# Tail of the expert phase: placement and early load of the last down-projection weights, order of the final PE work, and the final-norm squares

A Trainium2 kernel in raw Bass, reviewed for correctness before it was run.

## The reference

~~~python
import jax, jax.numpy as jnp
from jax import lax
import numpy as np
D_MODEL = 1024
BATCH = 1
SEQ = 256
DEPTH = 1
DEC_BATCH = 8
DEC_SEQ = 1
PAST_LEN = 1024
PAGE_SIZE = 128
R_HEADS = 4
R_DK = 128
R_DV = 256
R_CHUNK = 128
A_HEADS = 8
A_DH = 128
MOBA_BLOCK = 256
MOBA_TOPK = 3
Q_CHUNK = 64
ROPE_THETA = 10000.0
N_GROUPS = 4
EXPERTS_PER_GROUP = 8
N_EXPERTS = N_GROUPS * EXPERTS_PER_GROUP
D_EXPERT = 256
TOP_K_INNER = 2
EPS = 1e-6
R_QK_W = R_HEADS * R_DK
R_V_W = R_HEADS * R_DV
A_W = A_HEADS * A_DH
D_IN = 2 * R_QK_W + 2 * R_V_W + 3 * A_W + 2 * D_MODEL
kernel_name = 'retention_moba_hier_moe_step'
def rmsnorm(x, g):
    xf = x.astype(jnp.float32)
    y = xf * lax.rsqrt(jnp.mean(xf * xf, axis=-1, keepdims=True) + EPS)
    return (y * g.astype(jnp.float32)).astype(x.dtype)
def rope(x, pos):
    half = x.shape[-1] // 2
    inv = ROPE_THETA ** (-jnp.arange(half, dtype=jnp.float32) / half)
    ang = pos.astype(jnp.float32)[:, None] * inv[None, :]
    cos = jnp.cos(ang)[None, :, None, :]
    sin = jnp.sin(ang)[None, :, None, :]
    xf = x.astype(jnp.float32)
    x1, x2 = xf[..., :half], xf[..., half:]
    return jnp.concatenate([x1 * cos - x2 * sin, x2 * cos + x1 * sin], axis=-1).astype(x.dtype)
def project(h, w_in):
    z = jnp.einsum('bld,de->ble', h, w_in)
    sizes = (R_QK_W, R_QK_W, R_V_W, R_V_W, A_W, A_W, A_W, D_MODEL, D_MODEL)
    points = [sum(sizes[:i]) for i in range(1, len(sizes))]
    return jnp.split(z, points, axis=-1)
def retention_log_decay():
    return jnp.log(1.0 - 2.0 ** (-5.0 - jnp.arange(R_HEADS, dtype=jnp.float32)))
def retention_chunk(s, qkv):
    q, k, v = qkv
    L = q.shape[1]
    ld = retention_log_decay()
    i = jnp.arange(L, dtype=jnp.float32)
    diff = i[:, None] - i[None, :]
    dmask = jnp.where(diff >= 0, jnp.exp(ld[:, None, None] * jnp.maximum(diff, 0.0)), 0.0)
    qf, kf, vf = q.astype(jnp.float32), k.astype(jnp.float32), v.astype(jnp.float32)
    scores = jnp.einsum('bihd,bjhd->bhij', qf, kf) * dmask[None]
    inner = jnp.einsum('bhij,bjhe->bihe', scores, vf)
    cross = jnp.einsum('bihd,bhde->bihe', qf, s) * jnp.exp(ld[None, None, :, None] * (i + 1.0)[None, :, None, None])
    k_dec = kf * jnp.exp(ld[None, None, :, None] * (L - 1.0 - i)[None, :, None, None])
    s_new = s * jnp.exp(ld * L)[None, :, None, None] + jnp.einsum('bjhd,bjhe->bhde', k_dec, vf)
    return s_new, inner + cross
def retention(q, k, v, s0, chunk):
    B, L = q.shape[:2]
    nc = L // chunk
    def chunks(t):
        return t.reshape(B, nc, chunk, *t.shape[2:]).swapaxes(0, 1)
    s_fin, o = lax.scan(retention_chunk, s0, (chunks(q), chunks(k), chunks(v)))
    return s_fin, o.swapaxes(0, 1).reshape(B, L, R_HEADS, R_DV)
def retention_output(o, g):
    B, L = o.shape[:2]
    mu = jnp.mean(o, axis=-1, keepdims=True)
    var = jnp.mean(jnp.square(o - mu), axis=-1, keepdims=True)
    y = ((o - mu) * lax.rsqrt(var + EPS)).reshape(B, L, R_V_W)
    return (jax.nn.silu(g.astype(jnp.float32)) * y).astype(g.dtype)
def to_blocks(t):
    B, T, H, dh = t.shape
    nb = -(-T // MOBA_BLOCK)
    t = jnp.pad(t, ((0, 0), (0, nb * MOBA_BLOCK - T), (0, 0), (0, 0)))
    return t.reshape(B, nb, MOBA_BLOCK, H, dh).transpose(0, 3, 1, 2, 4)
def gather_blocks(blocks, idx):
    return jax.vmap(jax.vmap(lambda t, i: t[i]))(blocks, idx)
def moba_attend(q, kb, vb, kmean, q_pos):
    nb = kb.shape[2]
    own = q_pos // MOBA_BLOCK
    qf = q.astype(jnp.float32)
    gate = jnp.einsum('bhqd,bhnd->bhqn', qf, kmean)
    past = jnp.arange(nb)[None, :] < own[:, None]
    gate = jnp.where(past[None, None], gate, -jnp.inf)
    gval, gidx = lax.top_k(gate, min(MOBA_TOPK, nb))
    own_b = jnp.broadcast_to(own[None, None, :, None], gidx.shape[:-1] + (1,)).astype(gidx.dtype)
    idx = jnp.concatenate([gidx, own_b], axis=-1)
    ok = jnp.concatenate([jnp.isfinite(gval), jnp.ones(own_b.shape, dtype=bool)], axis=-1)
    kg = gather_blocks(kb, idx).astype(jnp.float32)
    vg = gather_blocks(vb, idx).astype(jnp.float32)
    key_pos = idx[..., None] * MOBA_BLOCK + jnp.arange(MOBA_BLOCK)
    mask = ok[..., None] & (key_pos <= q_pos[None, None, :, None, None])
    s = jnp.einsum('bhqd,bhqnkd->bhqnk', qf, kg)
    s = jnp.where(mask, s, -jnp.inf)
    sh = s.shape
    p = jax.nn.softmax(s.reshape(sh[:3] + (-1,)), axis=-1).reshape(sh)
    return jnp.einsum('bhqnk,bhqnkd->bhqd', p, vg).astype(q.dtype)
def moba(q, k_all, v_all, q_pos, q_chunk):
    B, L, H, dh = q.shape
    kb = to_blocks(k_all)
    vb = to_blocks(v_all)
    kmean = jnp.mean(kb.astype(jnp.float32), axis=3)
    nq = L // q_chunk
    qc = q.reshape(B, nq, q_chunk, H, dh).transpose(1, 0, 3, 2, 4)
    pc = q_pos.reshape(nq, q_chunk)
    o = lax.map(lambda a: moba_attend(a[0], kb, vb, kmean, a[1]), (qc, pc))
    return o.transpose(1, 0, 3, 2, 4).reshape(B, L, H * dh)
def token_mixers(h, pos, s0, k_past, v_past, r_chunk, q_chunk, w_in, w_ret_o, w_att_o, w_o):
    B, L, _ = h.shape
    rq, rk, rv, rg, aq, ak, av, gr, ga = project(h, w_in)
    rq = rope(rq.reshape(B, L, R_HEADS, R_DK), pos) * (R_DK ** -0.5)
    rk = rope(rk.reshape(B, L, R_HEADS, R_DK), pos)
    rv = rv.reshape(B, L, R_HEADS, R_DV)
    r_state, r_out = retention(rq, rk, rv, s0, r_chunk)
    ret = retention_output(r_out, rg)
    aq = rope(aq.reshape(B, L, A_HEADS, A_DH), pos) * (A_DH ** -0.5)
    ak = rope(ak.reshape(B, L, A_HEADS, A_DH), pos)
    av = av.reshape(B, L, A_HEADS, A_DH)
    if k_past is None:
        k_all, v_all = ak, av
    else:
        k_all = jnp.concatenate([k_past, ak.astype(k_past.dtype)], axis=1)
        v_all = jnp.concatenate([v_past, av.astype(v_past.dtype)], axis=1)
    att = moba(aq, k_all, v_all, pos, q_chunk)
    r = jnp.einsum('ble,ed->bld', ret, w_ret_o)
    a = jnp.einsum('ble,ed->bld', att, w_att_o)
    merged = jax.nn.sigmoid(gr) * r + jax.nn.sigmoid(ga) * a
    return jnp.einsum('bld,de->ble', merged, w_o), ak, av, r_state
def hier_moe(h, w_rg, b_rg, w_re, b_re, w_gate, w_up, w_down):
    glog = jnp.einsum('bld,dg->blg', h, w_rg).astype(jnp.float32) + b_rg.astype(jnp.float32)
    gprob = jax.nn.softmax(glog, axis=-1)
    g_idx = jnp.argmax(glog, axis=-1)
    g_w = jnp.max(gprob, axis=-1)
    elog = jnp.einsum('bld,dge->blge', h, w_re).astype(jnp.float32) + b_re.astype(jnp.float32)
    elog_sel = jnp.einsum('blge,blg->ble', elog, jax.nn.one_hot(g_idx, N_GROUPS, dtype=jnp.float32))
    ev, ei = lax.top_k(elog_sel, TOP_K_INNER)
    ew = jax.nn.softmax(ev, axis=-1)
    flat = g_idx[..., None] * EXPERTS_PER_GROUP + ei
    combine = jnp.sum(jax.nn.one_hot(flat, N_EXPERTS, dtype=jnp.float32) * (g_w[..., None] * ew)[..., None], axis=-2)
    a = jnp.einsum('bld,edf->blef', h, w_gate)
    u = jnp.einsum('bld,edf->blef', h, w_up)
    act = jax.nn.silu(a) * u * combine.astype(h.dtype)[..., None]
    return jnp.einsum('blef,efd->bld', act, w_down)
def setup_inputs(seed: int = 0) -> dict:
    key = jax.random.key(seed)
    ks = jax.random.split(key, 20)
    n_pages = PAST_LEN // PAGE_SIZE
    n_used = DEC_BATCH * n_pages
    n_pool = (n_used * 5 + 3) // 4
    perm = jax.random.permutation(ks[0], n_pool)
    page_table = perm[:n_used].reshape(DEC_BATCH, n_pages).astype(jnp.int32)
    f32 = jnp.float32
    nrm = lambda k, shape, s: jax.random.normal(k, shape, f32) * s
    return {
        'x_prompt': nrm(ks[1], (BATCH, SEQ, D_MODEL), 1.0),
        'x_sample': nrm(ks[2], (DEC_BATCH, DEC_SEQ, D_MODEL), 1.0),
        'cache_k': nrm(ks[3], (DEPTH, n_pool, PAGE_SIZE, A_HEADS, A_DH), 1.0),
        'cache_v': nrm(ks[4], (DEPTH, n_pool, PAGE_SIZE, A_HEADS, A_DH), 1.0),
        'state_ret': nrm(ks[5], (DEPTH, DEC_BATCH, R_HEADS, R_DK, R_DV), 0.1),
        'page_table': page_table,
        'norm_mix': 1.0 + nrm(ks[6], (DEPTH, D_MODEL), 0.02),
        'w_in': nrm(ks[7], (DEPTH, D_MODEL, D_IN), D_MODEL ** -0.5),
        'w_ret_o': nrm(ks[8], (DEPTH, R_V_W, D_MODEL), R_V_W ** -0.5),
        'w_att_o': nrm(ks[9], (DEPTH, A_W, D_MODEL), A_W ** -0.5),
        'w_o': nrm(ks[10], (DEPTH, D_MODEL, D_MODEL), D_MODEL ** -0.5),
        'norm_ffn': 1.0 + nrm(ks[11], (DEPTH, D_MODEL), 0.02),
        'w_router_group': nrm(ks[12], (DEPTH, D_MODEL, N_GROUPS), D_MODEL ** -0.5),
        'b_router_group': nrm(ks[13], (DEPTH, N_GROUPS), 0.01),
        'w_router_expert': nrm(ks[14], (DEPTH, D_MODEL, N_GROUPS, EXPERTS_PER_GROUP), D_MODEL ** -0.5),
        'b_router_expert': nrm(ks[15], (DEPTH, N_GROUPS, EXPERTS_PER_GROUP), 0.01),
        'w_gate': nrm(ks[16], (DEPTH, N_EXPERTS, D_MODEL, D_EXPERT), D_MODEL ** -0.5),
        'w_up': nrm(ks[17], (DEPTH, N_EXPERTS, D_MODEL, D_EXPERT), D_MODEL ** -0.5),
        'w_down': nrm(ks[18], (DEPTH, N_EXPERTS, D_EXPERT, D_MODEL), D_EXPERT ** -0.5),
        'norm_final': 1.0 + nrm(ks[19], (D_MODEL,), 0.02),
    }
def reference(x_prompt, x_sample, cache_k, cache_v, state_ret, page_table, norm_mix, w_in, w_ret_o,
              w_att_o, w_o, norm_ffn, w_router_group, b_router_group, w_router_expert, b_router_expert,
              w_gate, w_up, w_down, norm_final):
    B, S, _ = x_prompt.shape
    DB, DS, _ = x_sample.shape
    past_len = page_table.shape[1] * PAGE_SIZE
    pos_p = jnp.arange(S, dtype=jnp.int32)
    pos_s = past_len + jnp.arange(DS, dtype=jnp.int32)
    yp, ys = x_prompt, x_sample
    kp_l, vp_l, rp_l, ks_l, vs_l, rs_l = [], [], [], [], [], []
    for l in range(DEPTH):
        hp = rmsnorm(yp, norm_mix[l])
        s0 = jnp.zeros((B, R_HEADS, R_DK, R_DV), jnp.float32)
        mp, kp, vp, rp = token_mixers(hp, pos_p, s0, None, None, R_CHUNK, Q_CHUNK,
                                      w_in[l], w_ret_o[l], w_att_o[l], w_o[l])
        yp = yp + mp
        yp = yp + hier_moe(rmsnorm(yp, norm_ffn[l]), w_router_group[l], b_router_group[l],
                           w_router_expert[l], b_router_expert[l], w_gate[l], w_up[l], w_down[l])
        k_past = cache_k[l][page_table].reshape(DB, past_len, A_HEADS, A_DH)
        v_past = cache_v[l][page_table].reshape(DB, past_len, A_HEADS, A_DH)
        hs = rmsnorm(ys, norm_mix[l])
        ms, kn, vn, rn = token_mixers(hs, pos_s, state_ret[l].astype(jnp.float32), k_past, v_past, DS, DS,
                                      w_in[l], w_ret_o[l], w_att_o[l], w_o[l])
        ys = ys + ms
        ys = ys + hier_moe(rmsnorm(ys, norm_ffn[l]), w_router_group[l], b_router_group[l],
                           w_router_expert[l], b_router_expert[l], w_gate[l], w_up[l], w_down[l])
        kp_l.append(kp)
        vp_l.append(vp)
        rp_l.append(rp.astype(x_prompt.dtype))
        ks_l.append(kn.astype(cache_k.dtype))
        vs_l.append(vn.astype(cache_v.dtype))
        rs_l.append(rn.astype(state_ret.dtype))
    y_prompt = rmsnorm(yp, norm_final)
    y_sample = rmsnorm(ys, norm_final)
    k_prompt = jnp.stack(kp_l)
    v_prompt = jnp.stack(vp_l)
    ret_prompt = jnp.stack(rp_l)
    k_sample = jnp.stack(ks_l)
    v_sample = jnp.stack(vs_l)
    ret_sample = jnp.stack(rs_l)
    return (y_prompt, y_sample, k_prompt, v_prompt, ret_prompt, k_sample, v_sample, ret_sample)
_drawn_inputs = setup_inputs
def setup_inputs(seed=0):
    import zlib
    import numpy as np
    out = dict(_drawn_inputs(seed))
    spreads = {}
    factors = {'b_router_group': 8.0, 'b_router_expert': 5.99, 'norm_final': 2.826}
    for name, (base, spread) in spreads.items():
        noise = np.random.default_rng([zlib.crc32(name.encode()), seed]).standard_normal(out[name].shape)
        drawn = base * np.exp(spread * noise) if base else spread * noise
        out[name] = __import__('jax').numpy.asarray(drawn.astype(out[name].dtype))
    for name, factor in factors.items():
        out[name] = (out[name] * factor).astype(out[name].dtype)
    return out
~~~

## The kernel before

This version passed the check below.

Parts that the change does not touch are left out, as marked.

~~~python
from contextlib import ExitStack
import numpy as np
import concourse.bass as bass
from concourse import mybir
from concourse.alu_op_type import AluOpType as ALU
ACT = mybir.ActivationFunctionType
AX = mybir.AxisListType
F32 = mybir.dt.float32
I32 = mybir.dt.int32
P = 128
DM = 1024
KT = DM // P
S = 256
NB = 8
T = S + NB
RH, RDV = 4, 256
AH, DH = 8, 128
PAST = 1024
NPG = PAST // P
NPOOL = 80
G, EPG = 4, 8
NE = G * EPG
DE = 256
FB = DE // P
CAP = 32
TILES = P // CAP
NPAIR = NE // 2
NQUAD = NE // 4
ADD_AT = {(q, half): 4 * q + 6 + half + 2 * (q == 0) for q in range(NQUAD - 1) for half in range(2)}
EDGES = (T - 1) // CAP
XT = (2 * T) // (CAP + 1)
NT = NE + XT
BIG = 1.0e30
NOWHERE = 4096
SETS = 7
EPS = 1e-6
TOPK = 3
ROWS = (P, P, NB)
_WIDTHS = [("ident", P), ("ones", P), ("upper", P), ("causal", 3 * P), ("rmask", RH * P), ("rdec", RH * P),
# ... lines 40 to 45 left out
CW = _at
def shape_constants():
# ... lines 48 to 60 left out
    put("rdec", np.tile(np.exp(ld[:, None] * (i + 1)).reshape(1, -1), (P, 1)))
# ... lines 62 to 67 left out
    put("edge", np.tile(CAP * np.arange(1, EDGES + 1) - 0.5, (P, 1)))
    put("slot", np.tile(np.arange(CAP), (P, 1)))
    put("order", np.tile(64 - np.arange(NE), (P, 1)))
    put("val", i[:, None] + np.array([[T * k + P * t - NOWHERE for k in range(2) for t in range(3)]]))
    put("tile", np.tile(np.arange(XT), (P, 1)))
    put("diag", np.tile(np.eye(NB).reshape(1, -1), (P, 1)))
    put("own", np.tile(np.eye(AH), (NB, 1)), NB * AH)
    n, m = np.meshgrid(np.arange(4), np.arange(4), indexing="ij")
    put("before", np.tile((m < n).reshape(1, -1), (P, 1)))
    put("after", np.tile((m > n).reshape(1, -1), (P, 1)))
    put("spread", np.repeat(np.eye(NB), AH, 1), NB)
    return c
LD = [float(np.log(1.0 - 2.0 ** (-5.0 - h))) for h in range(RH)]
RING = 6
UC = 256
N_IN = 8192 // UC
N_ATT, N_RET, N_GATE = 12, 12, 8
N_O = DM // UC
N_V = NB * NPG // 2
V_SOON = 4
KRING = 4
# ... lines 89 to 96 left out
UNITS = unit_order()
AT = {u: i for i, u in enumerate(UNITS)}
U_MOE = len(UNITS)
# ... lines 100 to 117 left out
M_ROWS = 40
ROTATED = [*range(16), *range(24, 32)]
ROW_JOBS = [*range(24), *range(28, M_ROWS)]
N_ROWS = len(ROW_JOBS)
def row_jobs(m):
    return [(j, q) for j, q in enumerate(ROW_JOBS) if q + (2 if q in ROTATED else 1) == m]
SAMPLE_OUT_AT = (51, 52, 53, 54, 56, 57, 59, 60)
SAMPLE_AT = (49, 50, 52, 53, 55, 56, 58, 59)
def build(nc, x_prompt, x_sample, cache_k, cache_v, state_ret, page_table, norm_mix, w_in, w_ret_o, w_att_o,
# ... lines 127 to 129 left out
    with ctx:
        def sb(name, shape, dt=F32):
            return ctx.enter_context(nc.sbuf_tensor(name, shape, dt))
        def pb(name, shape):
            return ctx.enter_context(nc.psum_tensor(name, shape, F32))
        def sem(name):
            return ctx.enter_context(nc.semaphore(name))
        q_rows = nc.dram_tensor("q_rows", [NB, DM], F32, kind="Internal").ap()
        v_rows = nc.dram_tensor("v_rows", [NB, DM], F32, kind="Internal").ap()
        h2_rows = nc.dram_tensor("h2_rows", [T, DM], F32, kind="Internal").ap()
# ... lines 140 to 181 left out
        mT = hT
        heads = lambda ap: ap.rearrange("p (h e) -> p h e", h=RH)
        stt = [heads(xs[:, i, :]) for i in range(3)]
        qmask = zflat[:, 16 * T:16 * T + RH * NB * 32].rearrange("p (h b c) -> p h b c", h=RH, b=NB)
        ydec = zflat[:, 16 * T + RH * NB * 32:16 * T + RH * NB * 32 + RDV]
        zr = zret[:, :, :].rearrange("p a b -> p (a b)")
        sc64 = zr[0:64, 0:PAST]
        vo = zr[:, 0:512]
        part = lambda ap, at, n: [ap[:, at + T * k:at + T * (k + 1)] for k in range(n)]
        qT = part(headT[:, 0, :], 0, AH)
        kT = part(headT[:, 1, :], 0, 5) + part(zflat, 0, 3)
# ... lines 193 to 204 left out
        v_soon = [kall[:, 0:2048], kall[:, 2048:4096], zdec_all[:, 0:2048], zdec_all[:, 2048:4096]]
        xg = [rows_b[2 * CAP * i:2 * CAP * (i + 1), :] for i in range(2)]
        ysb = rows_a
        scores_f = scores[:, :, :].rearrange("p a b -> p (a b)")
        gate_up_w = [None, None] + [w.rearrange("p (a c) -> p a c", a=2) for w in (kall[:, 0:4096], zdec_all[:, :], zr[:, 0:4096])]
        gate_up_w += [headT[:, :, 0:2048], zflat[:, 0:4096].rearrange("p (a c) -> p a c", a=2)]
        down_w = [None, None, zflat[:, 4096:6144], hT[:, :, :].rearrange("p a b -> p (a b)")[:, 0:2048],
                  scr[:, 0:2048], qb_all[:, :, :].rearrange("p a b -> p (a b)"), cst[:, COL["causal"][0]:COL["causal"][0] + 2048]]
        for i in range(2):
            g = (U_MOE + 3 * i) % RING
            gate_up_w[i] = ring_all[:, g:g + 2, :]
            down_w[i] = ring[(g + 2) % RING]
        xgT = [gain[:, 512 * i:512 * (i + 1)] for i in range(2)]
        acT = [scores_f[:, 256 * i:256 * (i + 1)] for i in range(2)]
        hid = [qdT[:, 64 * i:64 * (i + 1)] for i in range(2)]
        pick = [t[:, :].rearrange("p (t c) -> p t c", t=3) for t in (sm, pT)]
        pickT = zt
        h2n = (gain, rows_a, rows_b)
        fbuf = [ring[i][:, 0:DM] for i in range(4)]
        fsam, fsq = ring[4][0:NB, 0:DM], ring[4][0:NB, DM:2 * DM]
        qrow, krow = zdec[:, 0:DM], zdec[:, DM:2 * DM]
        gst = sb("gst", [P, 2, 24])
        tidx_i = sb("tidx_i", [P, NT], I32)
        tcol = sb("tcol", [P, 2], I32)
        texp_i = sb("texp_i", [1, XT + 1], I32)
# ... lines 230 to 252 left out
        assert r_at[0] <= 2048
        zps = [pb(f"zps{i}", [P, 512]) for i in range(2)]
        nps = [pb(f"nps{i}", [P, 512]) for i in range(2)]
        bps = pb("bps", [P, 1024])
        mps = pb("mps", [P, 1024])
# ... lines 258 to 266 left out
        k_in = [sem(f"k_in{i}") for i in range(KRING)]
        v_used, page_done, dve, acts = map(sem, ("v_used", "page_done", "dve_chain", "act_chain"))
        h_ready, hT_ps, hT_done = map(sem, ("h_ready", "hT_ps", "hT_done"))
        z_ready, zt_done, n_ready, n_done = map(sem, ("z_ready", "zt_done", "n_ready", "n_done"))
        z_free = [sem(f"z_free{i}") for i in range(2)]
        rope_done, pchain = map(sem, ("rope_done", "pool_chain"))
        q_out, v_out = map(sem, ("q_rows_out", "v_rows_out"))
        qb_in = [sem(f"qb_in{i}") for i in range(2)]
        vb_in = [[sem(f"vb_in{i}{c}") for c in range(2)] for i in range(2)]
        out_done = sem("out_done")
        a_S, a_P, a_PT, a_PTc, a_O, a_Oc, a_mx, a_ex = map(sem, (
            "a_S", "a_P", "a_PT", "a_PTc", "a_O", "a_Oc", "a_mx", "a_ex"))
        r_B, r_Bc, r_Bs, r_qd, r_C, r_fin, r_N, r_X, r_Xc, r_silu, r_st = map(sem, (
            "r_B", "r_Bc", "r_Bs", "r_qd", "r_C", "r_fin", "r_N", "r_X", "r_Xc", "r_silu", "r_st"))
        r_root = sem("r_root")
        d_S, d_O, d_mul, d_N, d_X, d_Xc, d_qm = map(sem, (
            "d_S", "d_O", "d_mul", "d_N", "d_X", "d_Xc", "d_qm"))
        st_in = [sem(f"st_in{i}") for i in range(3)]
        st_out = [sem(f"st_out{i}") for i in range(3)]
        f_S, f_mx, f_ex, f_P, f_PT, f_PTc, f_att, f_new, f_nT = map(sem, (
            "f_S", "f_mx", "f_ex", "f_P", "f_PT", "f_PTc", "f_att", "f_new", "f_nT"))
        m_done, h2_out, pw_zero, f_vo, f_own = map(sem, ("m_done", "h2_out", "pw_zero", "f_vo", "f_own"))
        x_T, x_Tc, y_T, wr_done, l_T, l_Tc, t_log, h2_root = map(sem, (
            "x_T", "x_T_copied", "y_T", "router_scaled", "logits_T", "logits_T_copied", "t_log", "h2_root"))
        y_sq, t_oh, t_pos, t_lhs, t_idx, t_e2 = map(sem, (
            "y_square", "t_oh", "t_pos", "t_lhs", "t_idx", "t_e2"))
        t_exp, t_tabs = map(sem, (
            "t_exp", "t_tabs"))
        x_in2 = [sem(f"xg_in{i}") for i in range(2)]
        e_T, e_Tc, e_GU, e_sg, e_ac, e_H, e_Hc, e_D, e_Dc = map(sem, (
            "e_T", "e_Tc", "e_GU", "e_sg", "e_ac", "e_H", "e_Hc", "e_D", "e_Dc"))
        e_pick, e_pickT, e_pickTc, e_S, e_Sc, e_C = map(sem, ("e_pick", "e_pickT", "e_pickTc", "e_S", "e_Sc", "e_C"))
        gu_in = [sem(f"gate_up_in{i}") for i in range(SETS)]
        d_in = [sem(f"down_in{i}") for i in range(SETS)]
        o_w, d_last, past_wait = map(sem, ("o_w", "down_last", "past_wait"))
        o_x = [sem(f"o_x{t}") for t in range(3)]
        f_sq, f_gained, f_root, e_selx = map(sem, ("final_square", "final_gained", "final_root", "e_selx"))
        fgain = sem("fgain")
        block = ctx.enter_context(nc.Block())
        @block.sync
        def _(sp):
            for t in range(2):
                sp.dma_start(xs[:, t, :], x_prompt[0, P * t:P * (t + 1), :]).then_inc(s_x, 16)
            sp.dma_start(xs[0:NB, 2, :], x_sample.rearrange("b s d -> (b s) d")).then_inc(s_x, 16)
            sp.dma_start(ptab[:, :], page_table.rearrange("b n -> (b n)").rearrange("(o n) -> o n", o=1)).then_inc(s_tab, 16)
            def slot_free(n):
                if n < RING:
                    return
                kind, j = UNITS[n - RING]
                if kind == "v":
                    sp.wait_ge(v_used, j + 1)
                else:
                    sp.wait_ge(z_ready, 2 * (j + 1 + {"in": 0, "ret_o": N_IN, "att_o": N_IN + N_O, "w_o": N_IN + 2 * N_O}[kind]))
            def unit(n, out, src):
                slot_free(n)
                sp.dma_start(out, src).then_inc(slot_in[n % RING], 16)
            def col_unit(n, w, c, inner):
                src = w.rearrange("(p k) c -> p k c", k=KT) if inner else w.rearrange("(k p) c -> p k c", p=P)
                unit(n, ring[n % RING][:, :].rearrange("p (k c) -> p k c", k=KT), src[:, :, c:c + UC])
            def key_page(p):
# ... lines 327 to 402 left out
            def next_down(e):
                sp.wait_ge(e_D, 2 * ((e - SETS) // 4 + 1))
                down_in(e % SETS, e)
            downs = SETS
            for e in range(SETS, NE):
                sp.wait_ge(e_GU, e + 1 - SETS)
                gate_up_in(e % SETS, e)
                while downs <= min(e - (4 if e < 16 else 2), NE - 5):
                    next_down(downs)
                    downs += 1
            for e in range(downs, NE - 4):
                next_down(e)
            sp.wait_ge(e_D, 2 * ((NE - 1 - SETS) // 4 + 1))
            for half, signals in enumerate((d_in, None)):
                for e in range(NE - 4, NE):
                    sp.dma_start(down_w[e % SETS].rearrange("p (f n) -> p f n", f=FB)[:, :, 512 * half:512 * (half + 1)],
                                 w_down[0, bass.ds(e, 1), :, 512 * half:512 * (half + 1)].rearrange("o (f p) n -> p (o f) n", p=P)
                                 ).then_inc(signals[e % SETS] if signals else d_last, 16)
            sp.wait_ge(t_exp, 1)
            extra = sp.value_load(texp_i[0:1, XT:XT + 1], min_val=0, max_val=XT)
            with sp.If(extra > 0):
                with sp.Fori(0, XT // 2) as j:
                    for a in range(2):
                        ex = sp.value_load(texp_i[0:1, bass.ds(j * 2 + a, 1)], min_val=0, max_val=NE - 1)
                        sp.wait_ge(e_GU, j * 2 + (NE + a - 1))
                        gate_up_in(a, ex)
                        sp.wait_ge(e_D, j * 4 + (2 * NQUAD + 2 * a))
                        down_in(a, ex)
                sp.wait_ge(e_GU, NE + XT)
            sp.wait_ge(e_GU, NE)
            sp.dma_start(gain[:, :], norm_final.rearrange("(o d) -> o d", o=1).partition_broadcast(P)
                         .rearrange("p o d -> p (o d)")).then_inc(fgain, 16)
            for n, t in enumerate((0, 1)):
                sp.wait_ge(o_x[t], 1)
                sp.dma_start(y_prompt[0, P * t:P * (t + 1), :], fbuf[2 + t]).then_inc(o_w, 16)
            sp.wait_ge(o_w, 48)
        @block.gpsimd
        def _(pool):
# ... lines 441 to 515 left out
            with pool.If(extra > 0):
                with pool.Fori(0, XT) as j:
# ... lines 518 to 521 left out
                    gather(0, xg[0][0:CAP, :], tcol[0:CAP, 0:1])
                pool.wait_ge(e_Sc, 2 * NQUAD + 2 * XT)
            pool.wait_ge(e_Sc, 2 * NQUAD)
            pool.wait_ge(fgain, 16)
            pool.tensor_tensor(fbuf[1][0:NB, :], xs[0:NB, 2, :], gain[0:NB, :], ALU.mult).then_inc(f_gained, 1)
            pool.wait_ge(out_done, 16 * 6)
            for i in range(3):
                pool.wait_ge(st_out[i], 16 * len(range(i, NB, 3)))
        @block.scalar
        def _(act):
# ... lines 532 to 534 left out
            def load_x():
                for t in range(2):
                    act.dma_start(xs[:, t, :], x_prompt[0, P * t:P * (t + 1), :]).then_inc(s_x, 16)
                act.dma_start(xs[0:NB, 2, :], x_sample.rearrange("b s d -> (b s) d")).then_inc(s_x, 16)
            chain = [0]
            def link(ins):
# ... lines 541 to 545 left out
            act.wait_ge(s_x, 48)
            act.activation(qb[0][:, :], xs[:, 1, :], ACT.Square, accum_out=st[:, 13:14]).then_inc(h_sq, 1)
            act.wait_ge(s_gT, 16)
            for k in range(KT):
                act.wait_ge(hT_ps, k + 1)
                act.activation(hT[:, k, :], (zps + nps)[k % 4][:, 0:T], ACT.Copy, scale=gT[:, k:k + 1]).then_inc(hT_done, 1)
            act.dma_start(wr[:, :, 0:G], w_rg[0].rearrange("(k p) g -> p k g", p=P)).then_inc(s_router_in, 16)
            act.dma_start(fcol[:, :], norm_ffn.rearrange("o (k p) -> p (o k)", p=P), allow_slow_non_contiguous=True).then_inc(s_router_in, 16)
# ... lines 554 to 594 left out
            def attention(s):
# ... lines 596 to 602 left out
                if k == 1:
                    if h < AH:
                        act.wait_ge(a_mx, h + 1)
                        for t, (lo, hi) in enumerate(((0, 128), (128, 384))):
                            act.activation(sm[:, lo:hi], sm[:, lo:hi], ACT.Exp, bias=st[:, t:t + 1],
                                           accum_out=st[:, 2 + t:3 + t]).then_inc(a_ex, 1)
                    if h >= 1:
                        act.wait_ge(a_O, h)
# ... lines 611 to 628 left out
            for m in range(2 * N_IN):
# ... lines 630 to 636 left out
                elif m < 48:
                    copy(retT[:, m - 40, :], zps[m % 2][:, 0:T]).then_inc(zt_done, 1)
                else:
                    act.activation(sigT[:, m - 48, :], zps[m % 2][:, 0:T], ACT.Sigmoid).then_inc(z_free[m % 2], 1)
                if m % 2 == 1 and m // 2 + RING < N_IN:
                    next_weights(m // 2 + RING)
# ... lines 643 to 654 left out
            act.wait_ge(f_mx, 1)
            act.activation(sc64, sc64, ACT.Exp, bias=sm64[:, 2:3], accum_out=sm64[:, 3:4]).then_inc(f_ex, 1)
            act.activation(sm64[:, 4:5], sm64[:, 1:2], ACT.Exp, bias=sm64[:, 2:3]).then_inc(f_ex, 1)
            act.wait_ge(f_PT, 1)
# ... lines 659 to 665 left out
            for k in range(KT):
                act.wait_ge(x_T, k + 1)
                copy(xT[:, k, :], zps[k % 2][:, 0:T]).then_inc(x_Tc, 1)
            act.wait_ge(r_st, 16 * RH)
            act.wait_ge(v_used, N_V)
            copy(vo, nps[0][:, :]).then_inc(f_vo, 1)
            for k in range(8):
                m, q = 80 + k, N_ROWS + k
                act.wait_ge(z_ready, m + 1)
                act.wait_ge(n_ready, q - 1)
                if k >= 2:
                    act.wait_ge(y_T, k - 1)
                copy(zt[m % 2][:, :], zps[m % 2][:, 0:T]).then_inc(zt_done, 1)
                if k == 6:
                    act.wait_ge(n_done, 2 * (N_ROWS + 6))
                    for t in (0, 2):
                        act.activation(h2n[t][0:ROWS[t], 0:768], xs[0:ROWS[t], t, 0:768], ACT.Square,
                                       accum_out=st[0:ROWS[t], 6 + t:7 + t]).then_inc(y_sq, 1)
            act.wait_ge(l_T, 1)
            copy(lgs[:, :], bps[0:G + NE, 0:T]).then_inc(l_Tc, 1)
# ... lines 686 to 691 left out
            def silu(par, n):
                act.wait_ge(e_GU, n)
                act.activation(hid[par], nps[par][:, 0:64], ACT.Silu).then_inc(e_sg, 1)
            def h_copy(par, q, i, n, used):
                act.wait_ge(e_H, n)
                if used is not None:
                    act.wait_ge(e_D, used)
                copy(acT[q % 2][:, 64 * i:64 * (i + 1)], nps[par][:, 256:256 + FB * CAP]).then_inc(e_Hc, 1)
            def y_copy(bank, rows, half, n):
                act.wait_ge(e_D, n)
                copy(ysb[rows, 512 * half:512 * (half + 1)], bank[rows, :]).then_inc(e_Dc, 1)
            def pick_copy(q, rows, n):
                act.wait_ge(e_pickT, n)
                copy(pickT[q % 2][0:rows, :], zps[0][0:rows, 0:T]).then_inc(e_pickTc, 1)
            for e in range(NE):
                silu(e % 2, e + 1)
                if e >= 5 and e % 4 in (1, 2):
                    y_copy(zps[1], slice(0, P), e % 4 - 1, 2 * (e // 4 - 1) + e % 4)
                h_copy(e % 2, e // 4, e % 4, e + 1, 2 * (e // 4 - 1) if e >= 8 else None)
                if e % 4 == 2:
                    pick_copy(e // 4, P, e // 4 + 1)
            for half, bank in enumerate((zps[1], nps[0])):
                y_copy(bank, slice(0, P), half, 2 * NQUAD - 1 + half)
            act.wait_ge(t_exp, 1)
            extra = act.value_load(texp_i[0:1, XT:XT + 1], min_val=0, max_val=XT)
            with act.If(extra > 0):
                with act.Fori(0, XT) as j:
                    silu(0, j + (NE + 1))
                    h_copy(0, 0, 0, j + (NE + 1), None)
                    pick_copy(0, CAP, j + (NQUAD + 1))
                    for half in range(2):
                        y_copy(zps[1], slice(0, CAP), half, j * 2 + (2 * NQUAD + half + 1))
                    act.wait_ge(e_C, j + 3)
                    act.wait_ge(e_Sc, j * 2 + (2 * NQUAD + 2))
                    act.sem_inc(past_wait, 1)
            act.wait_ge(t_exp, 1)
            def square(t):
                act.wait_ge(e_C, t + 1)
                act.activation((fbuf[0], ring[5][:, 0:DM])[t], accs[t][:, :], ACT.Square,
                               accum_out=st[:, 12 + t:13 + t]).then_inc(f_sq, 1)
            square(0)
            act.wait_ge(e_Sc, 2 * NQUAD)
            act.activation(fsq, xs[0:NB, 2, :], ACT.Square, accum_out=st[0:NB, 14:15]).then_inc(f_sq, 1)
            square(1)
            act.wait_ge(f_root, 1)
            act.activation(fbuf[2], xs[:, 0, :], ACT.Copy, scale=st[:, 9:10]).then_inc(o_x[0], 1)
            act.wait_ge(f_gained, 1)
            act.activation(fsam, fbuf[1][0:NB, :], ACT.Copy, scale=st[0:NB, 11:12]).then_inc(o_x[2], 1)
            act.wait_ge(o_x[2], 1)
            act.dma_start(y_sample.rearrange("b s d -> (b s) d"), fsam).then_inc(o_w, 16)
            act.wait_ge(o_w, 48)
            act.wait_ge(r_st, 16 * RH)
        @block.tensor
        def _(pe):
            pe.wait_ge(s_ident, 16)
            def tr(out, in_, rows):
                return pe.transpose(out, in_, ident[0:rows, 0:rows])
            def all_tiles(ps, src, k):
                for t, r in enumerate(ROWS):
                    mm = tr(ps[:, P * t:P * t + r], src[0:r, t, k:DM:KT], r)
                return mm
            pe.wait_ge(s_x, 48)
            for k in range(KT):
                if k >= 4:
                    pe.wait_ge(hT_done, k - 3)
                all_tiles((zps + nps)[k % 4], xs, k).then_inc(hT_ps, 1)
            pe.wait_ge(h_rs, 1)
            for t, r in enumerate(ROWS):
                mm = pe.matmul(bps[:, P * t:P * t + r], st[0:r, 9 + t:10 + t].to_broadcast([r, P]), ident[0:r, 0:r],
                               start=True, stop=True)
            mm.then_inc(h_row, 1)
            pe.wait_ge(hT_done, KT - 2)
            pe.wait_ge(s_const, 16)
            def features(n, fb, m, rhs):
# ... lines 766 to 768 left out
                for k in range(KT):
                    if m == 0:
                        pe.wait_ge(h_ready, k + 1)
                    mm = pe.matmul(zps[m % 2][:, 0:T], w[:, k, P * fb:P * (fb + 1)], rhs[:, k, :],
                                   start=(k == 0), stop=(k == KT - 1))
                mm.then_inc(z_ready, 1)
# ... lines 775 to 1008 left out
            def x_tr(par, x_value, copied, picked, rows):
# ... lines 1010 to 1015 left out
                for k in range(KT):
                    at = slice(2 * CAP * par, 2 * CAP * par + rows)
                    mm = pe.transpose(zps[0][:, 2 * CAP * k:2 * CAP * k + rows], xg[par][0:rows, k:DM:KT], ident[at, at])
                mm.then_inc(e_T, 1)
            def gate_up(par, x, b, x_copied, landed):
                pe.wait_ge(e_Tc, x_copied)
                pe.wait_ge(gu_in[b], landed)
                w = gate_up_w[b].rearrange("p a (k f) -> p a k f", k=KT)
                for k in range(KT):
                    for q in range(TILES):
                        f = P * (q % 2) + 64 * (q // 2)
                        mm = pe.matmul(nps[par][CAP * q:CAP * (q + 1), 0:P].rearrange("p (a f) -> p a f", a=2),
                                       x[:, 2 * CAP * k:2 * CAP * k + CAP], w[:, :, k, f:f + 64], start=(k == 0), stop=(k == KT - 1),
                                       tile_position=(0, CAP * q), skip_group_check=True)
                mm.then_inc(e_GU, 1)
            def h_tr(par, n):
                pe.wait_ge(e_ac, n)
                pe.sem_inc(past_wait, 1)
                for h in range(2):
                    at = slice(64 * h, 64 * (h + 1))
                    mm = pe.matmul(nps[par][at, 256:256 + 64], hid[par][at, :], ident[at, at], start=True, stop=True,
                                   tile_position=(64 * h, 64 * h))
                mm.then_inc(e_H, 1)
            def down(bank, q, experts, half, h_copied):
                pe.wait_ge(e_Hc, h_copied)
                for b, landed in experts:
                    pe.wait_ge(d_in[b], landed)
                pe.sem_inc(past_wait, 1)
                for f in range(FB):
                    for i, (b, landed) in enumerate(experts):
                        mm = pe.matmul(bank[CAP * i:CAP * (i + 1), 0:512], acT[q % 2][:, 64 * i + CAP * f:64 * i + CAP * (f + 1)],
                                       down_w[b].rearrange("p (f n) -> p f n", f=FB)[:, f, 512 * half:512 * (half + 1)],
                                       start=(f == 0), stop=(f == FB - 1), tile_position=(0, CAP * i), skip_group_check=True)
                mm.then_inc(e_D, 1)
            def pick_turn(q, rows, n, x_copied):
                pe.wait_ge(e_pick, n)
                pe.wait_ge(e_Tc, x_copied)
                pe.sem_inc(past_wait, 1)
                for t, r in enumerate(ROWS):
                    mm = tr(zps[0][0:rows, P * t:P * t + r], pick[q % 2][0:r, t, 0:rows], r)
                mm.then_inc(e_pickT, 1)
            def add_rows(t, q, half, rows):
                return pe.matmul(accs[t][:, 512 * half:512 * (half + 1)], pickT[q % 2][0:rows, P * t:P * (t + 1)],
                                 ysb[0:rows, 512 * half:512 * (half + 1)], start=False, stop=True, skip_group_check=True)
            def sample_rows(bank, q, half, rows):
# ... lines 1061 to 1063 left out
            def quad_half(q, half):
                pe.wait_ge(e_pickTc, q + 1)
                pe.wait_ge(e_Dc, 2 * q + half + 1)
                for t in range(2):
                    add_rows(t, q, half, P)
                pe.wait_ge(e_Dc, y_n[0])
                if s_n[0]:
                    pe.wait_ge(e_Sc, s_n[0])
                sample_rows(zps[1], q, half, P)
                s_n[0] += 1
            def residual_in():
                pe.wait_ge(t_idx, 2)
                for t in range(2):
                    for half in range(2):
                        pe.matmul(accs[t][:, 512 * half:512 * (half + 1)], ident, xs[:, t, 512 * half:512 * (half + 1)],
                                  start=True, stop=True, skip_group_check=True)
            def pair_x(p):
                x_tr(p % 2, 16 * (p // 2 + 1), p if p >= 1 else None, (p - 1) // 2 if p >= 3 else None, 2 * CAP)
            def expert_gate_up(e):
                gate_up(e % 2, xgT[e // 2 % 2][:, CAP * (e % 2):], e % SETS, e // 2 + 1, 32 * (e // SETS + 1))
            def quad_down(q, half):
                last = q == NQUAD - 1 and half == 1
                if last:
                    pe.wait_ge(d_last, 64)
                if y_n[0] and not last:
                    pe.wait_ge(e_Dc, y_n[0])
                if s_n[0]:
                    pe.wait_ge(e_Sc, s_n[0])
                down(nps[0] if last else zps[1], q, [(e % SETS, 16 * (e // SETS + 1)) for e in range(4 * q, 4 * q + 4)],
                     half, 4 * q + 4)
                y_n[0] += 1
            pe.wait_ge(t_idx, 1)
            pair_x(0)
            for e in range(NE):
                expert_gate_up(e)
                if e % 2 == 0 and e // 2 + 1 < NPAIR:
                    pair_x(e // 2 + 1)
                if e >= 5 and e % 4 in (1, 2):
                    quad_down(e // 4 - 1, e % 4 - 1)
                h_tr(e % 2, e + 1)
                if e % 4 == 2:
                    pick_turn(e // 4, P, e // 4 + 1, min(e // 2 + 2, NPAIR))
                for (q, half), at in ADD_AT.items():
                    if at == e:
                        quad_half(q, half)
                if e == 2:
                    tile_base()
                if e == 4:
                    tile_rows()
                if e == 7:
                    residual_in()
            q = NQUAD - 1
            quad_down(q, 0)
            quad_down(q, 1)
            pe.wait_ge(e_pickTc, NQUAD)
            pe.wait_ge(e_Dc, 2 * NQUAD - 1)
            sample_rows(zps[1], q, 0, P)
            add_rows(0, q, 0, P)
            pe.wait_ge(e_Dc, 2 * NQUAD)
            sample_rows(nps[1], q, 1, P)
            add_rows(0, q, 1, P).then_inc(e_C, 1)
            add_rows(1, q, 0, P)
            add_rows(1, q, 1, P).then_inc(e_C, 1)
            pe.wait_ge(t_exp, 1)
            extra = pe.value_load(texp_i[0:1, XT:XT + 1], min_val=0, max_val=XT)
            with pe.If(extra > 0):
                with pe.Fori(0, XT // 2) as j:
                    for a in range(2):
                        x_tr(0, j * 32 + 16 * (a + NPAIR // 2 + 1), j * 2 + (a + NPAIR), j * 2 + (a + NQUAD), CAP)
                        gate_up(0, xgT[0], a, j * 2 + (a + NPAIR + 1), j * 32 + 32 * (-(-NE // SETS) + 1))
                        h_tr(0, j * 2 + (a + NE + 1))
                        pick_turn(0, CAP, j * 2 + (a + NQUAD + 1), j * 2 + (a + NPAIR + 1))
                        pe.wait_ge(e_Sc, j * 4 + (2 * a + 2 * NQUAD))
                        for half in range(2):
                            if half:
                                pe.wait_ge(e_Dc, j * 4 + (2 * a + 2 * NQUAD + 1))
                            down(zps[1], 0, [(a, j * 16 + 16 * (-(-NE // SETS) + 1))], half, j * 2 + (a + NE + 1))
                        pe.wait_ge(e_pickTc, j * 2 + (a + NQUAD + 1))
                        pe.wait_ge(e_Dc, j * 4 + (2 * a + 2 * NQUAD + 2))
                        pe.sem_inc(past_wait, 1)
                        for half in range(2):
                            for t in range(2):
                                mm = add_rows(t, 0, half, CAP)
                            if half:
                                mm.then_inc(e_C, 1)
                            sample_rows((zps, nps)[half][1], 0, half, CAP)
        @block.vector
        def _(v):
            chain = [0]
# ... lines 1153 to 1169 left out
            v.wait_ge(s_x, 48)
            link(v.tensor_tensor_reduce(junkx[:, :], xs[:, 0, :], xs[:, 0, :], 1.0, 0.0, ALU.mult, ALU.add, st[:, 12:13]))
            link(v.tensor_tensor_reduce(junkx[0:NB, :], xs[0:NB, 2, :], xs[0:NB, 2, :], 1.0, 0.0, ALU.mult, ALU.add,
                                        st[0:NB, 14:15]))
            v.wait_ge(h_sq, 1)
# ... lines 1175 to 1340 left out
            for k in range(8):
                m = 64 + k
                v.wait_ge(z_ready, m + 1)
                v.tensor_tensor(mT[:, k, :], zps[m % 2][:, 0:T], sigT[:, k, :], ALU.mult).then_inc(z_free[m % 2], 1)
            v.wait_ge(f_PT, 1)
            v.wait_ge(f_new, 8)
# ... lines 1347 to 1351 left out
            for k in range(8):
                m = 72 + k
                v.wait_ge(z_ready, m + 1)
                v.tensor_tensor(mtmp[k % 2], zps[m % 2][:, 0:T], sigT[:, 8 + k, :], ALU.mult).then_inc(z_free[m % 2], 1)
                v.wait_ge(z_free[m % 2], (m - 48) // 2 + 1)
                v.tensor_tensor(mT[:, k, :], mT[:, k, :], mtmp[k % 2], ALU.add).then_inc(m_done, 1)
# ... lines 1358 to 1499 left out
            def hidden(par, n):
                v.wait_ge(e_sg, n)
                v.tensor_tensor(hid[par], hid[par], nps[par][:, 64:128], ALU.mult).then_inc(e_ac, 1)
            def pick_rows(q):
                if q >= 2:
# ... lines 1505 to 1511 left out
            def sample_add(bank, half, n):
                v.wait_ge(e_S, n)
                at = xs[0:NB, 2, 512 * half:512 * (half + 1)]
                v.tensor_tensor(at, at, bank[0:NB, :], ALU.add).then_inc(e_Sc, 1)
            x_copy(0, 1, 2 * CAP)
            for e in range(NE):
# ... lines 1518 to 1526 left out
                for (q, half), at in ADD_AT.items():
                    if at == e:
                        sample_add(zps[1], half, 2 * q + half + 1)
                if e == 3:
                    tile_tables()
                if e == 5:
                    tile_rows()
                if e == 9:
                    tile_experts()
            sample_add(zps[1], 0, 2 * NQUAD - 1)
            sample_add(nps[1], 1, 2 * NQUAD)
            extra = v.value_load(texp_i[0:1, XT:XT + 1], min_val=0, max_val=XT)
            with v.If(extra > 0):
                with v.Fori(0, XT) as j:
                    x_copy(0, j + (NPAIR + 1), CAP)
                    hidden(0, j + (NE + 1))
                    v.wait_ge(e_pickT, j + NQUAD)
                    v.sem_inc(past_wait, 1)
                    shape = [P, 6, CAP]
                    v.tensor_tensor(selx, xA, xBw[:, :, bass.ds(j, 1)].to_broadcast(shape), ALU.mult).then_inc(e_selx, 1)
                    v.wait_ge(e_selx, j + 1)
                    v.sem_inc(past_wait, 1)
                    v.tensor_tensor(pick[0][:, :, 0:CAP], selx[:, 0:3, :], selx[:, 3:6, :], ALU.add).then_inc(e_pick, 1)
                    for half in range(2):
                        sample_add((zps, nps)[half][1], half, j * 2 + (2 * NQUAD + half + 1))
                    v.wait_ge(e_C, j + 3)
                    v.wait_ge(e_Sc, j * 2 + (2 * NQUAD + 2))
                    v.sem_inc(past_wait, 1)
            v.wait_ge(e_Sc, 2 * NQUAD)
            v.wait_ge(fgain, 16)
            v.wait_ge(f_sq, 1)
            link(v.tensor_tensor(xs[:, 0, :], accs[0][:, :], gain[:, :], ALU.mult))
            v.wait_ge(f_sq, 3)
            fx, fr, ft = st[:, 12:15], st[:, 9:12], st[:, 6:9]
            link(v.tensor_scalar(fx, fx, 1.0 / DM, EPS, ALU.mult, ALU.add))
            roots(fr, fx, ft)
            v.sem_inc(f_root, 1)
            v.scalar_tensor_tensor(out=fbuf[3], in0=accs[1][:, :], scalar=st[:, 10:11], in1=gain[:, :],
                                   op0=ALU.mult, op1=ALU.mult).then_inc(o_x[1], 1)
_IN = ["x_prompt", "x_sample", "cache_k", "cache_v", "state_ret", "page_table", "norm_mix", "w_in", "w_ret_o", "w_att_o",
       "w_o", "norm_ffn", "w_router_group", "b_router_group", "w_router_expert", "b_router_expert", "w_gate", "w_up",
       "w_down", "norm_final"]
_OUT = [(1, S, DM), (NB, 1, DM), (1, 1, S, AH, DH), (1, 1, S, AH, DH), (1, 1, RH, P, RDV), (1, NB, 1, AH, DH),
        (1, NB, 1, AH, DH), (1, NB, RH, P, RDV)]
def kernel(**inputs):
# ... lines 1572 to 1575 left out
    for name in _IN:
        a = np.ascontiguousarray(inputs[name])
        arrays["in_" + name] = a
        args.append(nc.dram_tensor("in_" + name, a.shape, mybir.dt.from_np(a.dtype), kind="ExternalInput").ap())
    arrays["shape_constants"] = shape_constants()
    args.append(nc.dram_tensor("shape_constants", [P, CW], F32, kind="ExternalInput").ap())
    for i, shape in enumerate(_OUT):
        args.append(nc.dram_tensor(f"out_{i}", list(shape), F32, kind="ExternalOutput").ap())
# ... lines 1584 to 1587 left out
~~~

## The change

The last expert's down weights get a home of their own in `xs[:, 0:2, :]`, which is free once the PE has copied the residual into PSUM. Expert 31 then no longer waits for quad 6 to release `down_w[3]`, and the last four loads start one quad sooner, guarded by a new `residual_read` semaphore. The PE does the half-0 additions of the last quad before the last half-1 down projection, so less work follows the final weights. The sample rows' sum of squares moves from ScalarE to VectorE, and VectorE starts the gain product of prompt tile 0 on `e_C` without waiting for ScalarE's square.

~~~diff
--- before.py
+++ after.py
@@ -213,8 +213,10 @@
         for i in range(2):
             g = (U_MOE + 3 * i) % RING
             gate_up_w[i] = ring_all[:, g:g + 2, :]
             down_w[i] = ring[(g + 2) % RING]
+        last_down = xs[:, 0:2, :].rearrange("p t d -> p (t d)")
+        down_of = lambda e: last_down if e == NE - 1 else down_w[e % SETS]
         xgT = [gain[:, 512 * i:512 * (i + 1)] for i in range(2)]
         acT = [scores_f[:, 256 * i:256 * (i + 1)] for i in range(2)]
         hid = [qdT[:, 64 * i:64 * (i + 1)] for i in range(2)]
         pick = [t[:, :].rearrange("p (t c) -> p t c", t=3) for t in (sm, pT)]
@@ -300,9 +302,9 @@
         d_in = [sem(f"down_in{i}") for i in range(SETS)]
         o_w, d_last, past_wait = map(sem, ("o_w", "down_last", "past_wait"))
         o_x = [sem(f"o_x{t}") for t in range(3)]
         f_sq, f_gained, f_root, e_selx = map(sem, ("final_square", "final_gained", "final_root", "e_selx"))
-        fgain = sem("fgain")
+        fgain, residual_read = map(sem, ("fgain", "residual_read"))
         block = ctx.enter_context(nc.Block())
         @block.sync
         def _(sp):
             for t in range(2):
@@ -411,12 +413,13 @@
                     next_down(downs)
                     downs += 1
             for e in range(downs, NE - 4):
                 next_down(e)
-            sp.wait_ge(e_D, 2 * ((NE - 1 - SETS) // 4 + 1))
+            sp.wait_ge(e_D, 2 * ((NE - 2 - SETS) // 4 + 1))
+            sp.wait_ge(residual_read, 1)
             for half, signals in enumerate((d_in, None)):
                 for e in range(NE - 4, NE):
-                    sp.dma_start(down_w[e % SETS].rearrange("p (f n) -> p f n", f=FB)[:, :, 512 * half:512 * (half + 1)],
+                    sp.dma_start(down_of(e).rearrange("p (f n) -> p f n", f=FB)[:, :, 512 * half:512 * (half + 1)],
                                  w_down[0, bass.ds(e, 1), :, 512 * half:512 * (half + 1)].rearrange("o (f p) n -> p (o f) n", p=P)
                                  ).then_inc(signals[e % SETS] if signals else d_last, 16)
             sp.wait_ge(t_exp, 1)
             extra = sp.value_load(texp_i[0:1, XT:XT + 1], min_val=0, max_val=XT)
@@ -729,10 +732,8 @@
                 act.wait_ge(e_C, t + 1)
                 act.activation((fbuf[0], ring[5][:, 0:DM])[t], accs[t][:, :], ACT.Square,
                                accum_out=st[:, 12 + t:13 + t]).then_inc(f_sq, 1)
             square(0)
-            act.wait_ge(e_Sc, 2 * NQUAD)
-            act.activation(fsq, xs[0:NB, 2, :], ACT.Square, accum_out=st[0:NB, 14:15]).then_inc(f_sq, 1)
             square(1)
             act.wait_ge(f_root, 1)
             act.activation(fbuf[2], xs[:, 0, :], ACT.Copy, scale=st[:, 9:10]).then_inc(o_x[0], 1)
             act.wait_ge(f_gained, 1)
@@ -1037,15 +1038,15 @@
                                    tile_position=(64 * h, 64 * h))
                 mm.then_inc(e_H, 1)
             def down(bank, q, experts, half, h_copied):
                 pe.wait_ge(e_Hc, h_copied)
-                for b, landed in experts:
+                for b, landed, _ in experts:
                     pe.wait_ge(d_in[b], landed)
                 pe.sem_inc(past_wait, 1)
                 for f in range(FB):
-                    for i, (b, landed) in enumerate(experts):
+                    for i, (_, _, w) in enumerate(experts):
                         mm = pe.matmul(bank[CAP * i:CAP * (i + 1), 0:512], acT[q % 2][:, 64 * i + CAP * f:64 * i + CAP * (f + 1)],
-                                       down_w[b].rearrange("p (f n) -> p f n", f=FB)[:, f, 512 * half:512 * (half + 1)],
+                                       w.rearrange("p (f n) -> p f n", f=FB)[:, f, 512 * half:512 * (half + 1)],
                                        start=(f == 0), stop=(f == FB - 1), tile_position=(0, CAP * i), skip_group_check=True)
                 mm.then_inc(e_D, 1)
             def pick_turn(q, rows, n, x_copied):
                 pe.wait_ge(e_pick, n)
@@ -1074,10 +1075,11 @@
             def residual_in():
                 pe.wait_ge(t_idx, 2)
                 for t in range(2):
                     for half in range(2):
-                        pe.matmul(accs[t][:, 512 * half:512 * (half + 1)], ident, xs[:, t, 512 * half:512 * (half + 1)],
+                        mm = pe.matmul(accs[t][:, 512 * half:512 * (half + 1)], ident, xs[:, t, 512 * half:512 * (half + 1)],
                                   start=True, stop=True, skip_group_check=True)
+                mm.then_inc(residual_read, 1)
             def pair_x(p):
                 x_tr(p % 2, 16 * (p // 2 + 1), p if p >= 1 else None, (p - 1) // 2 if p >= 3 else None, 2 * CAP)
             def expert_gate_up(e):
                 gate_up(e % 2, xgT[e // 2 % 2][:, CAP * (e % 2):], e % SETS, e // 2 + 1, 32 * (e // SETS + 1))
@@ -1088,9 +1090,9 @@
                 if y_n[0] and not last:
                     pe.wait_ge(e_Dc, y_n[0])
                 if s_n[0]:
                     pe.wait_ge(e_Sc, s_n[0])
-                down(nps[0] if last else zps[1], q, [(e % SETS, 16 * (e // SETS + 1)) for e in range(4 * q, 4 * q + 4)],
+                down(nps[0] if last else zps[1], q, [(e % SETS, 16 * (e // SETS + 1), down_of(e)) for e in range(4 * q, 4 * q + 4)],
                      half, 4 * q + 4)
                 y_n[0] += 1
             pe.wait_ge(t_idx, 1)
             pair_x(0)
@@ -1113,17 +1115,17 @@
                 if e == 7:
                     residual_in()
             q = NQUAD - 1
             quad_down(q, 0)
-            quad_down(q, 1)
             pe.wait_ge(e_pickTc, NQUAD)
             pe.wait_ge(e_Dc, 2 * NQUAD - 1)
             sample_rows(zps[1], q, 0, P)
             add_rows(0, q, 0, P)
+            add_rows(1, q, 0, P)
+            quad_down(q, 1)
             pe.wait_ge(e_Dc, 2 * NQUAD)
             sample_rows(nps[1], q, 1, P)
             add_rows(0, q, 1, P).then_inc(e_C, 1)
-            add_rows(1, q, 0, P)
             add_rows(1, q, 1, P).then_inc(e_C, 1)
             pe.wait_ge(t_exp, 1)
             extra = pe.value_load(texp_i[0:1, XT:XT + 1], min_val=0, max_val=XT)
             with pe.If(extra > 0):
@@ -1136,9 +1138,9 @@
                         pe.wait_ge(e_Sc, j * 4 + (2 * a + 2 * NQUAD))
                         for half in range(2):
                             if half:
                                 pe.wait_ge(e_Dc, j * 4 + (2 * a + 2 * NQUAD + 1))
-                            down(zps[1], 0, [(a, j * 16 + 16 * (-(-NE // SETS) + 1))], half, j * 2 + (a + NE + 1))
+                            down(zps[1], 0, [(a, j * 16 + 16 * (-(-NE // SETS) + 1), down_w[a])], half, j * 2 + (a + NE + 1))
                         pe.wait_ge(e_pickTc, j * 2 + (a + NQUAD + 1))
                         pe.wait_ge(e_Dc, j * 4 + (2 * a + 2 * NQUAD + 2))
                         pe.sem_inc(past_wait, 1)
                         for half in range(2):
@@ -1553,11 +1555,12 @@
                     v.wait_ge(e_Sc, j * 2 + (2 * NQUAD + 2))
                     v.sem_inc(past_wait, 1)
             v.wait_ge(e_Sc, 2 * NQUAD)
             v.wait_ge(fgain, 16)
-            v.wait_ge(f_sq, 1)
+            link(v.tensor_tensor_reduce(fsq, xs[0:NB, 2, :], xs[0:NB, 2, :], 1.0, 0.0, ALU.mult, ALU.add, st[0:NB, 14:15]))
+            v.wait_ge(e_C, 1)
             link(v.tensor_tensor(xs[:, 0, :], accs[0][:, :], gain[:, :], ALU.mult))
-            v.wait_ge(f_sq, 3)
+            v.wait_ge(f_sq, 2)
             fx, fr, ft = st[:, 12:15], st[:, 9:12], st[:, 6:9]
             link(v.tensor_scalar(fx, fx, 1.0 / DM, EPS, ALU.mult, ALU.add))
             roots(fr, fx, ft)
             v.sem_inc(f_root, 1)
~~~

## The check

The check is the build for the chip, then a run in the instruction-level simulator with its race detector on. The run must end, and the outputs must be finite and agree with the reference within bounds. The ways it can end:

A. it passes
B. a data race: two accesses to the same memory (SBUF, PSUM or DRAM) that nothing orders, a PSUM bank conflict among them
C. a semaphore race: a wait that different increments can meet, or an increment or clear that is not ordered with a wait and can change what the wait sees
D. deadlock or hang: instructions wait on each other for ever, whether the build finds the cycle, the simulator stops, or the run times out
E. NaN or inf turns up in an output or on the way
F. wrong values: finite, but they differ from the reference by more than the check allows
G. a read of memory that was never written or still holds another tile's data, or an access out of bounds
H. the build refuses the kernel: no space, an operand or instruction that the hardware rules do not allow, or a check of the builder such as low-precision accumulation
I. the chip stops the program with an error

## The review, before the run

**Load gate and `d_in[3]` (least trust).** The old gate was `2 * ((NE - 1 - SETS) // 4 + 1)` = 14, which is both halves of quad 6. The new gate is 2*((30-7)//4+1) = 12, which is quad 5.

For the buffers, 12 is enough. Experts 28, 29 and 30 reuse `down_w[0..2]`, last read for 21, 22 and 23, all in quad 5. Expert 31 goes to `xs`.

The semaphore did not move with the buffer. Expert 31 still signals `signals[e % SETS]`, which is `d_in[3]`, and expert 24 uses the same one. Experts 3, 10 and 17 bring it to 48, expert 24 to 64 and expert 31 to 80. Quad 6 waits for 64 and quad 7 for 80.

SP issues expert 24's load in its iteration e=26, after `e_D` >= 10. It issues expert 31's first half after `e_D` >= 12, `e_GU` >= 25 and `residual_read`. Quad 5 waits on `d_in[6]`, `d_in[0]`, `d_in[1]` and `d_in[2]` for experts 20 to 23, so `e_D` = 12 says nothing of expert 24. The first wait on its arrival is in `quad_down(6, 0)` at PE e=29.

Both DMAs can therefore be in flight on one semaphore. Unless another wait of the PE already covers expert 24's load, the wait for 64 can be met by 48 plus increments from expert 31, with `down_w[3]` still incomplete. The Trainium skill's DMA page says that issue order on one queue does not order completion, and asks for one semaphore per in-flight slot. The old gate of 14 closed this, because quad 6 had already passed its wait. A separate `d_last` keeps the second halves off the `d_in` semaphores.

**`accs[0]`, two readers.** `v.wait_ge(f_sq, 1)` became `v.wait_ge(e_C, 1)`. ScalarE's `square(0)` also starts on `e_C` >= 1, so both engines may read the same PSUM banks at once. The skill's PSUM page reports a collision for ScalarE and VectorE reads too. This is a second suspicion, but it comes at the very end, after quad 6. `accs[1]` is still ordered by `f_sq` >= 2.

**`xs[:, 0:2, :]`.** The last PE read as residual is `residual_in` at e=7, ordered by `residual_read`. Earlier uses precede the gathers that feed `e_D`. VectorE's final write to `xs[:, 0, :]` waits for `e_C`, raised by a PE matmul after the last down projection. Safe. The view merges two contiguous 1024-wide rows into 2048, and the f/n split matches `down_w`.

**PE reorder.** `sample_rows(zps[1], …)` and both half-0 `add_rows` need `e_Dc` >= 15 and `e_pickTc` >= 8, and both waits stand before them. The last down projection writes `nps[0]` after `e_Hc` >= 32, as before. `y_n` reaches 16, `s_n` stays 14, and `e_S` and `e_Sc` still reach 16. Safe.

**Deadlock.** SP issues both halves without a wait on quad 7. `residual_read` comes at e=7, far before it is needed. No cycle found.

**Sample square.** `fsq` is written after `e_Sc` >= 16, which implies the PE has finished the last down projection's ring reads. `fsam` and `fsq` are disjoint. `st[0:NB, 14:15]` is written through `link` on the engine that later reads it. `f_sq` now counts 2 and the wait is 2. Safe.

**Extra-tile loop.** `d_in[0]` and `d_in[1]` stand at 80, and the wait of 96 + 16j still matches. The new tuple carries `down_w[a]`. Safe.

**Numerics and shapes.** The same products are formed; only the addition order of separate accumulator regions changes. No new uninitialised read or illegal shape is visible.

Chances: A 15%, B 18%, C 60%, D 2%, E 1%, F 2%, G 1%, H 1%, I 0%.

Forecast: C.

## The result

The version failed with a data race.

~~~text
PsumBankConflict: PSUM bank conflict (core 0): DVE READ(bps) and the earlier Activation READ(bps) both use PSUM bank 4, partitions 0-31, and nothing orders them: the earlier instruction is Activation instruction #438 and engine DVE is only synchronized with Activation instructions through #437. Two engines may not access one 2048-byte PSUM bank within the same 32-partition quadrant at the same time, reads included and whether or not their bytes overlap (here partitions 0-127 on Activation and 0-127 on DVE): the bank is one single-ported RAM per partition and the hardware does not arbitrate. On trn2 the NEFF runs to completion and NRT reports TRAINIUM_NC_ERROR_TYPE_PSUM_COLLISION (NRT_EXEC_COMPLETED_WITH_ERR, code 1004), a colliding read can return corrupted data and a colliding Activation or DVE write is mostly dropped; measured for every pairing of a PE write, an Activation read or write and a DVE read or write in one block, clean across quadrants and across banks. Order the two with a semaphore wait, or put them on different banks. (neuron-cc's scheduler fences such pairs, in a pass concourse does not run; Tile serializes the accesses to each PSUM bank.)
Prior Instruction I-3404 : ACT Activation wait:S[e_C]>=1 out=[dt.float32@ring_all_set:[[12288, 128], [1, 1024]], dt.float32@st_set+12:[[16, 128], [1, 1]]] in=[dt.float32@bps_set:[[1024, 128], [1, 1024]], 0, 1, 0] func=ActivationFunctionType.Square  update:S[final_square]++1
Current Instruction I-8741 : DVE TensorTensor wait:S[e_C]>=1 out=[dt.float32@xs_set:[[3072, 128], [1, 1024]]] in=[dt.float32@bps_set:[[1024, 128], [1, 1024]], dt.float32@gain_set:[[1024, 128], [1, 1024]]] op=AluOpType.mult  update:S[dve_chain]++1
~~~

## The repair

A later version passed the same check. Against the failing version:

~~~diff
--- before.py
+++ after.py
@@ -1551,19 +1551,19 @@
                     v.tensor_tensor(pick[0][:, :, 0:CAP], selx[:, 0:3, :], selx[:, 3:6, :], ALU.add).then_inc(e_pick, 1)
                     for half in range(2):
                         sample_add((zps, nps)[half][1], half, j * 2 + (2 * NQUAD + half + 1))
                     v.wait_ge(e_C, j + 3)
                     v.wait_ge(e_Sc, j * 2 + (2 * NQUAD + 2))
                     v.sem_inc(past_wait, 1)
             v.wait_ge(e_Sc, 2 * NQUAD)
             v.wait_ge(fgain, 16)
             link(v.tensor_tensor_reduce(fsq, xs[0:NB, 2, :], xs[0:NB, 2, :], 1.0, 0.0, ALU.mult, ALU.add, st[0:NB, 14:15]))
-            v.wait_ge(e_C, 1)
+            v.wait_ge(f_sq, 1)
             link(v.tensor_tensor(xs[:, 0, :], accs[0][:, :], gain[:, :], ALU.mult))
             v.wait_ge(f_sq, 2)
             fx, fr, ft = st[:, 12:15], st[:, 9:12], st[:, 6:9]
             link(v.tensor_scalar(fx, fx, 1.0 / DM, EPS, ALU.mult, ALU.add))
             roots(fr, fx, ft)
             v.sem_inc(f_root, 1)
             v.scalar_tensor_tensor(out=fbuf[3], in0=accs[1][:, :], scalar=st[:, 10:11], in1=gain[:, :],
                                    op0=ALU.mult, op1=ALU.mult).then_inc(o_x[1], 1)
 _IN = ["x_prompt", "x_sample", "cache_k", "cache_v", "state_ret", "page_table", "norm_mix", "w_in", "w_ret_o", "w_att_o",
~~~

## Why

**The lines at fault.** VectorE's `v.wait_ge(f_sq, 1)` became `v.wait_ge(e_C, 1)` in front of `link(v.tensor_tensor(xs[:, 0, :], accs[0][:, :], gain[:, :], ALU.mult))`. ScalarE's `square(0)` begins with `act.wait_ge(e_C, t + 1)`, which is also `e_C` >= 1 for t = 0, and it reads `accs[0][:, :]`.

**How the message comes about.** The PE raises `e_C` to 1 at the end of `add_rows(0, q, 1, P).then_inc(e_C, 1)`. That one increment releases both engines. Neither waits for the other's read.

The two instructions in the message match these lines. The Activation is a Square that reads `bps_set`, accumulates into `st_set+12` and updates `final_square`, which is `square(0)`. The DVE TensorTensor multiplies `bps_set` by `gain_set` into `xs_set`. Both show `wait:S[e_C]>=1`, so `accs[0]` is `bps`.

Each reads 1024 fp32 per partition over partitions 0 to 127, which is two whole 2 KiB banks in every quadrant. The message names bank 4, partitions 0-31. Waiting on `e_C` orders VectorE behind the PE and behind ScalarE work the PE had waited for. It does not order VectorE behind `square(0)`, hence "only synchronized with Activation instructions through #437" with the Square at #438.

Neither access writes PSUM, so no value depends on their order. The conflict is over the bank itself.

**Before the change.** `f_sq` reached 1 only when `square(0)` completed, so waiting for 1 put VectorE's read after ScalarE's. The PE's `e_C` lies further back in that chain, so replacing one wait with the other dropped the edge between the two readers.

**The repair.** It is one line: `v.wait_ge(e_C, 1)` goes back to `v.wait_ge(f_sq, 1)`. The increment sits on the Square itself, ScalarE issues `square(0)` before `square(1)`, and the sample square no longer adds to `f_sq`. So 1 means that `square(0)` is done. This is a real ordering, not a silenced check, and it still implies `e_C` >= 1. The later `v.wait_ge(f_sq, 2)` was already right and guards the read of `accs[1]`.

**What had nothing to do with it.** The repaired version keeps the rest of the change and passes. That covers `last_down` in `xs`, `residual_read`, the gate lowered from 14 to 12, the PE reorder and the square moved to VectorE. The shared `d_in[3]`, which the review ranked first, is among these unchanged lines.

**What the evidence does not settle.** The pass shows that the check raises nothing about `d_in[3]`. It does not show why. Code left out may order the two loads, or the simulator may order DMAs more strictly than a chip does. By the printed lines, nothing makes SP wait for expert 24's arrival before it issues expert 31's first half on the same semaphore.

## On a chip

Yes, if the two reads overlap in time. The Trainium skill's PSUM page reports that a ScalarE read and a VectorE read of one bank and quadrant raise `PSUM_COLLISION` (status 1004) and that colliding readers mostly get wrong data, which here would feed the norm statistic or `y_prompt`. The kernel was not run on a chip, so whether the two streams really overlap there is open. The repaired version still lets the loads for experts 24 and 31 share `d_in[3]`, and its pass does not clear that point for a chip.

## The review in hindsight

The review found the true cause but chose another letter. Under "`accs[0]`, two readers" it named the replaced wait, the shared start on `e_C` >= 1 and the rule on read pairs. It then wrote "This is a second suspicion, but it comes at the very end, after quad 6" and gave B 18% against 60% for C.

That step ranked by position in the program, which settles the letter only if the earlier suspicion is reported. It was not. The `d_in[3]` argument rests on how DMA completions behave on a chip, and the review did not ask whether the check models that. The repaired version, with those lines unchanged, passed.

The `accs[0]` suspicion did not depend on how DMA completions are modelled. Both waits are printed, both operands are the whole of `accs[0]`, and no printed line closes the gap. On the printed code it was the firmer of the two, since `down_in`, which loads expert 24, is among the lines left out. By the pass alone, the `d_in[3]` point is unreported rather than disproved.

The rest held up: the load gates for the buffers, the residual read, the PE reorder, the `f_sq` count of 2 and the extra-tile waits are all unchanged in the version that passed.

## What to carry to other kernels

When a wait on a consumer's semaphore is swapped for a wait on the producer's, list every engine the producer releases and see whether two of them touch the same PSUM bank and quadrant. Two unordered reads by different engines count as a conflict there, so "nobody writes it" does not close the question. When several suspicions stand, follow up each one; for a forecast, ask of each whether both sides are printed and whether the check is known to report it, and do not rank by which comes first in the program alone.
